# A change to a kernel

A Trainium2 kernel in raw Bass. Each change is traced through the code before it is run; then its result is given, and at the end why.

## The inputs

From the reference program:

~~~python
D_MODEL = 1024
BATCH = 1
SEQ = 256
DEPTH = 1
D_MIX = D_MODEL
MLA_HEADS = 8
MLA_NOPE = 64
MLA_ROPE = 32
MLA_V = 64
MLA_Q_RANK = 384
MLA_KV_RANK = 256
ROPE_BASE = 10000.0
MOBA_HEADS = 8
MOBA_HEAD_DIM = 64
MOBA_BLOCK = 256
MOBA_TOPK = 3
Q_BLOCK = 128
D_FF = 2816
FFN_RES = 0.5
EPS = 1e-6
NEG_INF = -1e30
IN_SPLITS = (MLA_Q_RANK, MLA_KV_RANK, MLA_ROPE,
             MOBA_HEADS * MOBA_HEAD_DIM, MOBA_HEADS * MOBA_HEAD_DIM, MOBA_HEADS * MOBA_HEAD_DIM)
D_IN = sum(IN_SPLITS)
D_CAT = MLA_HEADS * MLA_V + MOBA_HEADS * MOBA_HEAD_DIM
DEPTH_2 = 2
CHUNK = 64
N_MIXERS = 4
NORM_EPS = 1e-6
PLE_DIM = 256
SSD_D_INNER = 2 * D_MODEL
SSD_HEAD_DIM = 64
SSD_HEADS = SSD_D_INNER // SSD_HEAD_DIM
SSD_GROUPS = 4
SSD_HEADS_PER_GROUP = SSD_HEADS // SSD_GROUPS
SSD_STATE = 128
SSD_CONV = 4
SSD_CONV_DIM = SSD_D_INNER + 2 * SSD_GROUPS * SSD_STATE
SSD_IN_DIM = SSD_D_INNER + SSD_CONV_DIM + SSD_HEADS
RET_HEADS = 4
RET_QK_DIM = D_MODEL // RET_HEADS
DIFF_HEADS = 8
def setup_inputs(seed=0):
    out = dict(first_inputs(seed))
    for name, value in second_inputs(seed + 1).items():
        if name != "x":
            out[name + "_2"] = value
    return out
def setup_inputs(seed=0):
    import zlib
    import numpy as np
    out = dict(_drawn_inputs(seed))
    spreads = {}
    factors = {'ffn1_norm': 4.05,
     'mix_norm': 4.4,
     'mla_q_norm': 8.0,
     'mla_kv_norm': 8.0,
     'ffn2_norm': 5.013,
     'ffn_norm_2': 5.385,
     'ple_norm_2': 5.606,
     'ret_norm_2': 3.23}
    for name, (base, spread) in spreads.items():
        noise = np.random.default_rng([zlib.crc32(name.encode()), seed]).standard_normal(out[name].shape)
        drawn = base * np.exp(spread * noise) if base else spread * noise
        out[name] = __import__('jax').numpy.asarray(drawn.astype(out[name].dtype))
    for name, factor in factors.items():
        out[name] = (out[name] * factor).astype(out[name].dtype)
    return out
~~~

## The kernel

This version passes the check below. Parts that the changes do not touch are left out, as marked.

~~~python
from contextlib import ExitStack
import numpy as np
import concourse.bass as bass
from concourse import mybir
ALU = mybir.AluOpType
ACT = mybir.ActivationFunctionType
AX_X = mybir.AxisListType.X
F32 = mybir.dt.float32
F32R = mybir.dt.float32r
I32 = mybir.dt.int32
U32 = mybir.dt.uint32
P = 128
S = 256
NT = S // P
# ... lines 15 to 19 left out
BANK = 512
# ... lines 21 to 27 left out
NOPE, VD, HD, HEADS = 64, 64, 64, 8
QK = NOPE + ROPE
LATENT = Q_RANK + KV_RANK + ROPE
MOBA = HEADS * HD
SOFT_RING = 3
TRI = 3 * P
DI = 2048
SSD_HEADS, SSD_GROUPS, SSD_P = 32, 4, 64
HEADS_OF_GROUP = SSD_HEADS // SSD_GROUPS
SSD_RING = 4
TURN_BANKS = ((0, 1, 6, 7, 2, 3, 4, 5), (4, 5, 6, 7, 0, 1, 2, 3))
CONV_DIM = DI + 2 * SSD_GROUPS * P
# ... lines 40 to 46 stand in the diff
        Z_STEP_OF_HEAD[head] = step
        step += 1
        if step % KD == 0:
            Z_DONE_AT[head] = step // KD - 1
assert step == SSD_GROUPS * KD
SPLIT_AT_HEAD = {max(head - 4, 1): z_step // 4 for head, z_step in Z_STEP_OF_HEAD.items() if z_step % 4 == 0 and z_step >= 8}
# ... lines 53 to 64 left out
C_ID, C_TRI, C_STRI = 0, 128, 256
C_MASK = 384
C_MASKT = C_MASK + TRI
C_INV = C_MASKT + TRI
# ... lines 69 to 72 left out
R_COS = R_DECAY + RET_HEADS * TRI
# ... lines 74 to 77 left out
T_OF = {n: i for i, n in enumerate((N_FFN1, N_MIX, N_FFN2, N_SSD, N_PEER0, N_PLE0, N_RET, N_PEER1, N_PLE1))}
ROW_OF = {n: i for i, n in enumerate((N_FINAL1, N_PEER0, N_PEER1, N_FINAL))}
(E_FFN1, E_MIX, E_FFN2, E_SSD, E_RET) = range(5)
BUSY_BEFORE = {N_FFN1: 0, N_MIX: 3, N_FFN2: 3, N_SSD: 10, N_PEER0: 0, N_PEER1: 0}
WHOLE_NO = {n: i for i, n in enumerate(BUSY_BEFORE)}
TURN_BANK = 4
TILE_NO = {(n, t): NT * i + t for i, n in enumerate((N_PLE0, N_RET, N_PLE1)) for t in range(NT)}
# ... lines 85 to 108 left out
SPLIT_NO = {u: i for i, u in enumerate(SPLIT_UNITS)}
# ... lines 110 to 137 left out
def build(nc, x, pos_row, pos_col, consts_d, ret_consts_d, vecs_d, gains_d, gain_cols_d, wide_d, units_d, conv_d, pt_d, uv0, uv1, out):
    with ExitStack() as ctx:
        def sb(name, shape, dt=F32):
            return ctx.enter_context(nc.sbuf_tensor(name, shape, dt))
        def sem(name):
            return ctx.enter_context(nc.semaphore(name))
# ... lines 144 to 147 left out
        bank = [ctx.enter_context(nc.psum_tensor(f"bank{i}", [P, BANK], F32)) for i in range(8)]
# ... lines 149 to 169 left out
        ident = consts[:, C_ID:C_ID + P]
        tri = consts[:, C_TRI:C_TRI + P]
# ... lines 172 to 179 left out
        ARENA = 23808
        arena, arena_rounded = twins("arena", [P, ARENA])
        def region(offsets, name, *dims, place=arena):
            size = int(np.prod(dims))
            at = offsets[0]
            offsets[0] += size
            assert offsets[0] <= ARENA, (name, offsets[0])
            flat = place[:, at:at + size]
            if len(dims) == 1:
                return flat
            letters = "abcd"[:len(dims)]
            return flat.rearrange(f"p ({' '.join(letters)}) -> p {' '.join(letters)}",
                                  **{k: v for k, v in zip(letters[1:], dims[1:])})
        def parts(offsets, name, *dims):
            return [region(offsets, f"{name}_{part}", *dims, place=arena_rounded) for part in ("hi", "lo")]
        at = [0]
        sg = region(at, "sg", 2, 2, S)
        h_full = region(at, "h_full", 2, S)
        hT = parts(at, "hT", 2, 2, S)
# ... lines 199 to 203 left out
        cT = parts(at, "cT", 5, S)
# ... lines 205 to 213 left out
        dist = region(at, "dist", TRI)
        far = region(at, "far", TRI)
# ... lines 216 to 218 left out
        at = [at_k]
# ... lines 220 to 223 left out
        at = [at_soft]
        nbias = region([at_q], "nbias", SOFT_RING, TRI)
        sbias = region(at, "sbias", SOFT_RING, TRI)
        prob = region(at, "prob", SOFT_RING, TRI)
        probT = region(at, "probT", SOFT_RING, TRI)
# ... lines 229 to 237 left out
        at = [0]
        bc = region(at, "bc", 8, S)
        z = region(at, "z", NT, DI)
        at_xs = at[0]
        xs = region(at, "xs", NT, DI)
        xdt = region(at, "xdt", NT, DI)
        y = region(at, "y", NT, DI)
        at_conv = at[0]
# ... lines 246 to 261 stand in the diff
        rv = region(at, "rv", NT, DI)
        rgate = region(at, "rgate", NT, DI)
        ro = region(at, "ro", NT, DI)
        rot = region(at, "rot", 2, 2, 2, S)
        rsd = region(at, "rsd", 2, TRI)
        ret_consts = region(at, "ret_consts", R_END)
        decay = ret_consts[:, R_DECAY:R_DECAY + RET_HEADS * TRI].rearrange("p (h c) -> p h c", c=TRI)
        ret_cos = ret_consts[:, R_COS:R_COS + S]
        ret_sin = ret_consts[:, R_SIN:R_SIN + S]
        roT = parts([0], "roT", 16, S)
        at = [0]
        rows_uv = region(at, "rows_uv", SLOTS, 2 * D)
        pT = parts([at[0]], "pT", 2, S)
# ... lines 275 to 281 left out
        at = [0]
# ... lines 283 to 374 left out
        cum_ready = sem("cum_ready")
# ... lines 376 to 379 left out
        xs_ready = sem("xs_ready")
        z_ready = sem("z_ready")
        z_gated = sem("z_gated")
        skip_ready = sem("skip_ready")
# ... lines 384 to 389 stand in the diff
        w_used = sem("w_used")
        y_gated = sem("y_gated")
        grp_squared = sem("grp_squared")
        grp_mean = sem("grp_mean")
# ... lines 394 to 417 left out
        gather_turn = sem("gather_turn")
        dot_done = sem("dot_done")
        gelu_done = sem("gelu_done")
        diag_ready = sem("diag_ready")
# ... lines 422 to 427 stand in the diff
                eng.wait_ge(x_loaded[t], 16)
            elif n == N_SSD:
                eng.wait_ge(normed, 2 * N_FINAL1 + t + 1)
            else:
# ... lines 432 to 435 left out
        def _(sp):
# ... lines 437 to 452 left out
            for layer, first in enumerate((A_PLE0 + 1, A_PLE1 + 1)):
# ... lines 454 to 467 left out
        def _(pool):
            def gathers(layer):
                table = (uv0, uv1)[layer]
                done = layer * ROWS * TOPK
                def two_rows(pair, i):
                    for par in range(2):
                        if pair == 0 and par == 0:
                            pool.wait_ge(expert_early, layer + 1)
                        else:
                            pool.wait_ge(expert_ready, i * 2 + (layer * (ROWS + 1) + 2 * pair + par + 1))
                        for k in range(TOPK):
                            if (pair, par, k) == (0, 0, EARLY_ROWS):
                                pool.wait_ge(expert_ready, layer * (ROWS + 1) + 1)
                            slot = k % SLOTS
                            pool.wait_ge(slot_free, i * (2 * TOPK) + (done + SLOTS * layer + (2 * pair + par) * TOPK + k + 1))
# ... lines 483 to 494 left out
            for t in range(NT):
                nc.gpsimd.tensor_tensor(
                    y[:, t, :].rearrange("p (h c) -> p h c", c=SSD_P), xs[:, t, :].rearrange("p (h c) -> p h c", c=SSD_P),
                    vecs[:, V_SKIP:V_SKIP + SSD_HEADS].unsqueeze(2).to_broadcast([P, SSD_HEADS, SSD_P]),
                    ALU.mult).then_inc(skip_ready, 1)
# ... lines 500 to 516 left out
        def _(act):
            n_act = [0]
            def link(ins):
                n_act[0] += 1
                ins.then_inc(act_order, 1)
                act.wait_ge(act_order, n_act[0])
            def copy(o, i):
                return nc.scalar.activation(o, i, ACT.Copy)
            units_split = [0]
            def high_part(u, i=0):
# ... lines 527 to 530 left out
                copy(w_hi[:, no % HIGHS, :], lw[:, u % RING, :]).then_inc(hi_ready, 1)
# ... lines 532 to 543 left out
            def norm(n, ahead=0):
# ... lines 545 to 548 left out
                for t in range(NT):
# ... lines 550 to 552 left out
                    nc.scalar.activation(rt[:, t:t + 1], ss[:, t:t + 1], ACT.Sqrt, bias=eps, scale=1.0 / D).then_inc(root_ready, 1)
# ... lines 554 to 556 left out
                if n in T_OF:
                    for b in range(4):
                        act.wait_ge(turned, 4 * WHOLE_NO[n] + b + 1)
                        for e in range(2):
                            k = 2 * b + e
                            ins = nc.scalar.activation(xT[0][:, k, :], bank[TURN_BANK + b][:, e * S:(e + 1) * S], ACT.Identity,
                                                       scale=gain_col[:, T_OF[n], k:k + 1])
# ... lines 564 to 566 left out
            def root_tile(n, t):
# ... lines 568 to 570 left out
                nc.scalar.activation(rt[:, t:t + 1], ss[:, t:t + 1], ACT.Sqrt, bias=eps, scale=1.0 / D).then_inc(root_ready, 1)
# ... lines 572 to 599 left out
            def angles():
                act.wait_ge(ang_ready, 1)
                nc.scalar.activation(sin[:, :, :], ang[:, :, :], ACT.Sin)
                nc.scalar.activation(cos[:, :, :], ang[:, :, :], ACT.Sin, scale=0.5).then_inc(sin_ready, 1)
            def attention():
                multiplied(A_MIX + 3)
                copy(u1[:, 0, 0:LATENT // 2], bank[0][:, 0:LATENT // 2])
                copy(u1[:, 0, LATENT // 2:], bank[1][:, 0:LATENT // 2]).then_inc(latent_act, 1)
                for i in range(0, 4, 2):
                    multiplied(A_MIX + 3 + i + 1)
                    copy(mqkT[:, 2 * i:2 * i + 2, :], bank[4 + i][:, :].rearrange("p (k s) -> p k s", s=S)).then_inc(mqk_act, 1)
# ... lines 611 to 622 left out
                for t in range(NT):
                    copy(mv[:, t, :], bank[t][:, :]).then_inc(mv_act, 1)
                for i, n in enumerate((2, 2, 1)):
                    act.wait_ge(cT_done, i + 1)
                    copy(cT[0][:, 2 * i:2 * i + n, :], bank[2 + i][:, 0:n * S].rearrange("p (k s) -> p k s", s=S)).then_inc(cT_act, 1)
                multiplied(A_MIX + 11)
                for t in range(NT):
                    for c in range(2):
                        copy(q[:, t, 4 * c:4 * c + 4, :], bank[(5, 6, 7, 2)[2 * t + c]][:, 0:4 * QK].rearrange("p (h c) -> p h c", c=QK)).then_inc(q_act, 1)
                multiplied(A_MIX + 12)
                for t in range(NT):
                    for c in range(2):
                        src = bank[(0, 1, 3, 4)[2 * t + c]][:, :].rearrange("p (h c) -> p h c", c=NOPE + VD)
                        copy(kf[:, t, 4 * c:4 * c + 4, 0:NOPE], src[:, :, 0:NOPE]).then_inc(kv_act, 1)
                        copy(vv[:, t, 4 * c:4 * c + 4, :], src[:, :, NOPE:]).then_inc(kv_act, 1)
                for i in range(0, 8, 2):
                    act.wait_ge(qkT_done, i + 1)
                    dst = (qT, kT)[i // 4]
                    copy(dst[0:QK, 2 * (i % 4):2 * (i % 4) + 2, :], bank[i][0:QK, :].rearrange("p (h s) -> p h s", s=S)).then_inc(qkT_act, 1)
                def exps_of(g):
# ... lines 643 to 646 left out
                    nc.scalar.activation(prob[:, slot, 0:P], sbias[:, slot, 0:P], ACT.Exp, bias=nmax[:, slot, 0:1],
                                         accum_out=psum_of[:, 0, g:g + 1])
                    nc.scalar.activation(prob[:, slot, P:], sbias[:, slot, P:], ACT.Exp, bias=nmax[:, slot, 1:2],
                                         accum_out=psum_of[:, 1, g:g + 1]).then_inc(p_ready, 1)
                def probT_copy(g):
# ... lines 652 to 654 left out
                    copy(probT[:, g % SOFT_RING, :], bank[2 + g % 2][:, 0:TRI]).then_inc(pT_ready, 1)
# ... lines 656 to 661 left out
                for b in range(4):
                    act.wait_ge(catT_done, b + 1)
                    copy(xT[0][:, 2 * b:2 * b + 2, :], bank[b][:, :].rearrange("p (k s) -> p k s", s=S)).then_inc(catT_act, 1)
# ... lines 665 to 668 left out
            def group_turn(m):
                dst = (yT, roT)[m]
                for i in range(8):
                    act.wait_ge(yT_done, 8 * m + i + 1)
                    copy(dst[0][:, 2 * i:2 * i + 2, :], bank[TURN_BANKS[m][i]][:, :].rearrange("p (k s) -> p k s", s=S)).then_inc(yT_act, 1)
# ... lines 674 to 676 left out
            def ssd():
                act.wait_ge(vecs_loaded, 16)
                nc.scalar.activation(ssd_a[:, :], vecs[:, V_ALOG:V_ALOG + SSD_HEADS], ACT.Exp)
                multiplied(A_SSD + 2)
                copy(dt_turned[0:SSD_HEADS, :], bank[6][0:SSD_HEADS, 0:S]).then_inc(dt_moved, 1)
                act.wait_ge(dt_abs, 1)
                nc.scalar.activation(dts[:, 2], dts[:, 1], ACT.Exp, scale=-1.0).then_inc(dt_exp, 1)
                act.wait_ge(dt_one, 1)
                nc.scalar.activation(dts[:, 4], dts[:, 3], ACT.Ln).then_inc(dt_log, 1)
                def first_tap(i):
# ... lines 687 to 691 left out
                    for e in range(2):
                        c = 2 * i + e
                        nc.scalar.activation(conv_acc[:, i % 2, e, :], bank[i % 4][:, e * S:(e + 1) * S], ACT.Identity,
                                             bias=conv[:, c, 4:5], scale=conv[:, c, 3:4]).then_inc(conv_first, 1)
# ... lines 696 to 704 left out
                def xs_copy(i):
                    act.wait_ge(xs_done, i + 1)
                    copy(xs[:, :, 2 * P * i:2 * P * (i + 1)], bank[4 + i % 2][:, :].rearrange("p (t n) -> p t n", t=NT)).then_inc(xs_ready, 1)
                for i in range(CONV_PAIRS + 2):
                    if i < CONV_PAIRS:
                        first_tap(i)
                    if 1 <= i <= CONV_PAIRS:
# ... lines 712 to 728 stand in the diff
                    for t in range(NT):
                        copy(z[:, t, c * BANK:(c + 1) * BANK], bank[6 + t][:, :]).then_inc(z_ready, 1)
                def silu(c):
                    act.wait_ge(z_ready, NT * (c + 1))
                    for t in range(NT):
                        part = z[:, t, c * BANK:(c + 1) * BANK]
                        nc.scalar.activation(part, part, ACT.Silu).then_inc(z_gated, 1)
                def squares(g, tiles=range(NT)):
                    for t in tiles:
# ... lines 738 to 740 left out
                        nc.scalar.activation(xn[:, 0, 0:GROUP], y[:, t, g * GROUP:(g + 1) * GROUP], ACT.Square,
                                             accum_out=gss[:, t, g:g + 1]).then_inc(grp_squared, 1)
                for i in range(SSD_HEADS):
                    decay_of(i)
                    g, e = i // HEADS_OF_GROUP - 1, i % HEADS_OF_GROUP
# ... lines 746 to 754 left out
                silu(SSD_GROUPS - 1)
                squares(SSD_GROUPS - 2)
                square_root_table(N_FINAL + 1)
                for g in range(SSD_GROUPS - 1):
                    group_root(0, g)
                squares(SSD_GROUPS - 1)
                group_root(0, SSD_GROUPS - 1)
                group_turn(0)
            def retention():
                for c in range(4):
                    multiplied(A_RET + 2 * (c + 1))
                    copy(rv[:, 0, c * BANK:(c + 1) * BANK], bank[4 + 2 * (c % 2)][:, :]).then_inc(rv_act, 1)
# ... lines 767 to 789 left out
            def peer_keys(layer):
# ... lines 791 to 793 left out
                copy(wide[:, :], lw[:, first % RING, :]).then_inc(lw_used, 1)
                act.dma_start(pt_whole, pt_d[:, layer]).then_inc(pt_loaded, 16)
            def peer(layer):
                first = (A_PEER0, A_PEER1)[layer]
                def queries(i):
# ... lines 799 to 801 left out
                    copy(pqT[:, i % 2], bank[4 + i % 2][:, :].rearrange("p (k s) -> p k s", s=S)).then_inc(pq_act, 1)
                def scores(i):
                    act.wait_ge(score_done, 8 * layer + i + 1)
                    src = bank[6 + i % 2][:, :].rearrange("p (t k) -> p t k", t=NT)
                    for t in ((slice(0, NT),) if i < 7 else (slice(0, 1), slice(1, 2))):
                        dst = score[:, 0:ROWS, :].rearrange("p (t r) k -> p t r k", t=NT)[:, t, i, :]
                        copy(dst, src[:, t, :]).then_inc(score_act, 1)
# ... lines 809 to 818 left out
                def beside(slot):
# ... lines 820 to 826 left out
                    if slot == PROJ_AT - 8:
                        split((A_PLE0, A_PLE1)[layer] + 1)
                        act.wait_ge(pt_loaded, 16 * (layer + 1))
                        copy(pT[0], pt_whole).then_inc(pT_high, 1)
# ... lines 831 to 911 left out
        def _(dve):
            n_dve = [0]
            V = nc.vector
            def link(ins):
                n_dve[0] += 1
                ins.then_inc(dve_order, 1)
                dve.wait_ge(dve_order, n_dve[0])
            units_split = [0]
            def low_part(u, i=0):
                no = SPLIT_NO[u]
                dve.wait_ge(hi_ready, i * 12 + (no + 1))
                V.tensor_tensor(w_lo[:, u % RING, :], lw[:, u % RING, :], w_hi[:, no % HIGHS, :].bitcast(F32),
                                ALU.subtract).then_inc(lo_ready, 1)
# ... lines 925 to 981 left out
            def add_to_h(sources, scale=None, last=True):
                for i, (b, t, c) in enumerate(sources):
                    part = h[:, t, c:c + BANK]
# ... lines 985 to 996 left out
            def ffn(f):
                first = (A_FFN1, A_FFN2)[f]
                def hidden(j, i=0):
# ... lines 1000 to 1009 left out
                    V.tensor_tensor(hT[1][:, j % 2], h_full[:, :, :], hT[0][:, j % 2].bitcast(F32), ALU.subtract).then_inc(hT_ready, 1)
# ... lines 1011 to 1024 left out
            def positions():
# ... lines 1026 to 1032 left out
                spans = ((0, 0, P), (1, P, S))
# ... lines 1034 to 1042 left out
                parts = (6.25, 0.03125, 31.0 / 16384.0)
# ... lines 1044 to 1063 left out
            def attention():
# ... lines 1065 to 1081 left out
                for i, n in enumerate((2, 2, 1)):
                    dve.wait_ge(cT_act, i + 1)
                    low_of(cT, slice(2 * i, 2 * i + n), bank[2 + i][:, 0:n * S]).then_inc(cT_dve, 1)
                kr = Q_RANK + KV_RANK
                link(rope(u1[:, :, kr:kr + HALF], u1[:, :, kr + HALF:], [P, NT, HALF]))
                for t in range(NT):
                    V.tensor_copy(kf[:, t, :, NOPE:], u1[:, t, kr:].unsqueeze(1).to_broadcast([P, HEADS, ROPE])).then_inc(k_built, 1)
# ... lines 1089 to 1096 left out
                def normalise(m):
                    heads = slice(m * HEADS, (m + 1) * HEADS)
# ... lines 1099 to 1106 left out
                for g in range(2 * HEADS):
                    bias = mask
# ... lines 1109 to 1111 left out
                    if g >= HEADS:
                        bias = nbias[:, g % SOFT_RING, :]
# ... lines 1114 to 1117 left out
                    scale = float(np.float32(QK ** -0.5)) if g < HEADS else HD ** -0.5
                    slot = g % SOFT_RING
                    V.scalar_tensor_tensor(sbias[:, slot, :], bank[g % 2][:, 0:TRI], scale, bias, ALU.mult, ALU.add).then_inc(s_read, 1)
# ... lines 1121 to 1126 left out
                for b in range(4):
                    dve.wait_ge(catT_act, b + 1)
                    low_of(xT, slice(2 * b, 2 * b + 2), bank[b][:, :]).then_inc(catT_dve, 1)
# ... lines 1130 to 1133 left out
            def group_mean(m, g):
                dve.wait_ge(grp_squared, 8 * m + 2 * (g + 1))
                V.tensor_scalar(gms[:, :, g:g + 1], gss[:, :, g:g + 1], 1.0 / GROUP, EPS, ALU.mult, ALU.add).then_inc(grp_mean, 1)
            def group_norm(m, g, src, gate):
# ... lines 1138 to 1141 left out
                for t in range(NT):
                    part = src[:, t, g * GROUP:(g + 1) * GROUP]
                    ins = V.scalar_tensor_tensor(part, part, grs[:, t, g:g + 1], wide[:, g * GROUP:(g + 1) * GROUP], ALU.mult, ALU.mult)
                    if gate is not None:
                        link(ins)
                        ins = V.tensor_tensor(part, part, gate[:, t, g * GROUP:(g + 1) * GROUP], ALU.mult)
                    ins.then_inc(grp_ready, 1)
            def group_out(m, src, gate=None):
                dst = (yT, roT)[m]
                def low(g):
                    for i in (2 * g, 2 * g + 1):
                        dve.wait_ge(yT_act, 8 * m + i + 1)
                        low_of(dst, slice(2 * i, 2 * i + 2), bank[TURN_BANKS[m][i]][:, :]).then_inc(yT_dve, 1)
                for g in range(4):
# ... lines 1156 to 1158 left out
                    if g == 0 and m == 0:
                        group_mean(0, SSD_GROUPS - 1)
                    if g >= 1:
                        low(g - 1)
                    if g == 2:
                        split((A_PEER0, A_PEER1)[m] - 8 + HIGHS)
                low(3)
# ... lines 1166 to 1168 left out
            def ssd():
                raw, mag, e, one, log, rest, inv, dt, ncum, a = (dts[:, i] for i in range(10))
# ... lines 1171 to 1173 left out
                for t in range(NT):
                    link(V.tensor_tensor(raw[:, t, :], bank[7][:, t * SSD_HEADS:(t + 1) * SSD_HEADS], vecs[:, V_DTB:V_DTB + SSD_HEADS], ALU.add))
# ... lines 1176 to 1179 left out
                link(V.scalar_tensor_tensor(rest, one, -1.0, e, ALU.add, ALU.subtract))
                link(V.reciprocal(inv, one))
                link(V.tensor_tensor(rest, rest, inv, ALU.mult))
                dve.wait_ge(dt_log, 1)
                link(V.tensor_tensor(rest, log, rest, ALU.subtract))
                link(V.scalar_tensor_tensor(dt, raw, 0.0, rest, ALU.max, ALU.add))
                V.scalar_tensor_tensor(a, dt, -1.0, ssd_a[:, :].unsqueeze(1).to_broadcast([P, NT, SSD_HEADS]), ALU.mult, ALU.mult).then_inc(a_ready, 1)
                def cums():
# ... lines 1188 to 1201 stand in the diff
                    split(A_SSD + 1 + i + 1 + AHEAD)
                    dve.wait_ge(conv_first, 2 * (i + 1))
                    for tap in range(1, 4):
                        for e2 in range(2):
                            c = 2 * i + e2
                            acc = conv_acc[:, i % 2, e2, tap:]
                            ins = V.scalar_tensor_tensor(acc, bank[i % 4][:, e2 * S:(e2 + 1) * S - tap], conv[:, c, 3 - tap:4 - tap], acc,
                                                         ALU.mult, ALU.add)
                        if tap < 3:
                            link(ins)
                    ins.then_inc(conv_done, 1)
# ... lines 1213 to 1222 stand in the diff
                    if g == 0:
                        dve.wait_ge(skip_ready, NT)
                    for t in tiles:
                        part = y[:, t, g * GROUP:(g + 1) * GROUP]
                        link(V.tensor_tensor(part, bank[2 + 2 * (g % 2) + t][:, :], part, ALU.add))
                        V.tensor_tensor(part, part, z[:, t, g * GROUP:(g + 1) * GROUP], ALU.mult).then_inc(y_gated, 1)
# ... lines 1229 to 1238 stand in the diff
                    if g >= 0 and e in (6, 7):
                        gate_y(g, (e - 6,))
                    if g >= 1 and e == 5:
                        group_mean(0, g - 1)
                group_mean(0, SSD_GROUPS - 2)
                gate_y(SSD_GROUPS - 1)
                group_out(0, y)
            def retention():
# ... lines 1247 to 1250 left out
                for i in range(8):
# ... lines 1252 to 1254 left out
                    V.tensor_tensor(by_cos, src, ret_cos.unsqueeze(1).to_broadcast([P, 2, S]), ALU.mult)
                    link(V.tensor_tensor(by_sin, src, ret_sin.unsqueeze(1).to_broadcast([P, 2, S]), ALU.mult))
                    dst = (rqT, rkT)[i // 4]
                    V.tensor_tensor(dst[:, 2 * (i % 4), :], by_cos[:, 0, :], by_sin[:, 1, :], ALU.subtract)
                    V.tensor_tensor(dst[:, 2 * (i % 4) + 1, :], by_sin[:, 0, :], by_cos[:, 1, :], ALU.add).then_inc(rotated, 1)
                for i in range(RET_HEADS):
# ... lines 1261 to 1263 left out
                    V.tensor_tensor(rsd[:, i % 2, :], bank[4 + i % 2][:, 0:TRI], decay[:, i, :], ALU.mult).then_inc(rsd_ready, 1)
# ... lines 1265 to 1277 left out
            def peer(layer):
# ... lines 1279 to 1285 left out
                def sums(of, n):
                    half = n // EARLY_ROWS
                    shape = [P, half, n, EARLY_ROWS]
                    return V.tensor_tensor(of[:, 0:n * n].rearrange("p (c a b) -> p c a b", c=half, a=n),
                                           top_v[:, 0, 0:n].unsqueeze(1).unsqueeze(3).to_broadcast(shape),
                                           top_v[:, 1, 0:n].rearrange("p (c b) -> p c b", c=half).unsqueeze(2).to_broadcast(shape), ALU.add)
# ... lines 1292 to 1294 left out
                def first_pick():
                    flat = [cand[:, i].rearrange("p a b -> p (a b)") for i in range(2)]
                    whole, early, late = slice(0, TOPK), slice(0, EARLY_ROWS), slice(EARLY_ROWS, TOPK)
                    def experts(at, n):
# ... lines 1299 to 1301 left out
                        for c, marks in enumerate((iota, iota_pos)):
                            ins = V.tensor_tensor(hot[:, c, at, 0:n], sel_f[:, c, at].unsqueeze(2).to_broadcast(shape),
                                                  marks[:, 0:n].unsqueeze(1).to_broadcast(shape), ALU.is_equal)
                        link(ins)
                        for c in range(2):
                            ins = V.tensor_tensor(hot[:, c, at, 0:n], hot[:, c, at, 0:n],
                                                  top_f[:, c, 0:n].unsqueeze(1).to_broadcast(shape), ALU.mult)
# ... lines 1309 to 1409 left out
                def beside(slot):
# ... lines 1411 to 1415 left out
                    if slot == PROJ_AT - 5:
                        dve.wait_ge(pT_high, layer + 1)
                        V.tensor_tensor(pT[1], pt_whole, pT[0].bitcast(F32), ALU.subtract).then_inc(pT_low, 1)
# ... lines 1419 to 1457 left out
            def ple(layer):
                n, first = (N_PLE0, N_PLE1)[layer], (A_PLE0, A_PLE1)[layer] + 1
                def gated(c, t):
                    part = slice(c * BANK, (c + 1) * BANK)
# ... lines 1462 to 1503 left out
        def _(pe):
            unit = [0]
            def mm(o, lhsT, rhs, start, stop, **more):
                return nc.tensor.matmul(o, lhsT, rhs, start=start, stop=stop, **more)
# ... lines 1508 to 1524 left out
            def both(parts, *at):
# ... lines 1526 to 1641 left out
            def attention():
# ... lines 1643 to 1682 left out
                def scores(g):
# ... lines 1684 to 1687 left out
                    mm(bank[g % 2][:, P:TRI], qh[:, P:S], kh[:, :], True, True).then_inc(s_done, 1)
                def turn(g):
# ... lines 1690 to 1692 left out
                    for b in range(3):
                        ins = nc.tensor.transpose(bank[2 + g % 2][:, b * P:(b + 1) * P], prob[:, g % SOFT_RING, b * P:(b + 1) * P], ident)
                    ins.then_inc(pT_done, 1)
                def values(g):
# ... lines 1697 to 1700 left out
                    mm(o[0], probT[:, g % SOFT_RING, 0:P], v[0], True, True)
                    mm(o[1], probT[:, g % SOFT_RING, P:2 * P], v[0], True, False)
                    mm(o[1], probT[:, g % SOFT_RING, 2 * P:], v[1], False, True).then_inc(pv_done, 1)
# ... lines 1704 to 1710 left out
                for b in range(4):
                    if b % 2 == 0:
                        pe.wait_ge(attn_ready, b + 2)
                    for k in range(2):
                        for t in range(NT):
                            ins = nc.tensor.transpose(bank[b][:, k * S + t * P:k * S + (t + 1) * P], attn[:, t, (2 * b + k) * P:(2 * b + k + 1) * P], ident)
# ... lines 1717 to 1720 left out
            def group_out(m, src, srcT):
                def turn(g):
# ... lines 1723 to 1726 left out
                    for i in (2 * g, 2 * g + 1):
                        for k in range(2):
                            for t in range(NT):
                                ins = nc.tensor.transpose(bank[TURN_BANKS[m][i]][:, k * S + t * P:k * S + (t + 1) * P], src[:, t, (2 * i + k) * P:(2 * i + k + 1) * P], ident)
                        ins.then_inc(yT_done, 1)
                if m == 0:
                    pe.wait_ge(e_ready, SSD_HEADS)
# ... lines 1734 to 1738 left out
                for c in range(2):
                    steps = row_steps([(bank[TURN_BANKS[m][2 * c + t]][:, :], t, 0, BANK) for t in range(NT)], srcT, (4, 4, 4, 4), BANK, c == 1)
                    if c == 0:
                        for g in (2, 3):
                            for _ in range(4):
                                next(steps)
                            turn(g)
                    for _ in steps:
                        pass
            def ssd():
                def steps():
                    w = [a[:, 0:KD * SSD_HEADS].rearrange("p (k n) -> p k n", k=KD) for a in next_unit()]
                    for k in range(KD):
                        ins = product(bank[6][0:SSD_HEADS, 0:S], both(w, ALL, k, ALL), both(xT, ALL, k, ALL), k == 0, k == KD - 1)
                    ins.then_inc(lw_used, 1)
                    pe.wait_ge(dt_moved, 1)
                    for t in range(NT):
                        ins = nc.tensor.transpose(bank[7][:, t * SSD_HEADS:(t + 1) * SSD_HEADS], dt_turned[0:SSD_HEADS, t * P:(t + 1) * P],
                                                  ident[0:SSD_HEADS, 0:SSD_HEADS])
                    ins.then_inc(dt_back, 1)
                def cums():
                    pe.wait_ge(a_ready, 1)
                    a = dts[:, 9]
                    for t in range(NT):
# ... lines 1763 to 1769 stand in the diff
                    if i >= 2:
                        pe.wait_ge(xs_ready, i - 1)
                    for t in range(NT):
                        for e in range(2):
                            ins = nc.tensor.transpose(bank[4 + i % 2][:, (2 * t + e) * P:(2 * t + e + 1) * P],
                                                      conv_out[:, i % 2, e, t * P:(t + 1) * P], ident)
# ... lines 1776 to 1785 left out
                        xs_turn(i - 2)
                def gates():
                    for c in range(SSD_GROUPS):
                        if c >= 1:
                            pe.wait_ge(z_ready, NT * c)
# ... lines 1791 to 1834 stand in the diff
                turn_tile(N_RET, 0)
                for c in range(4):
                    if c >= 2:
                        pe.wait_ge(rv_act, c - 1)
                        pe.wait_ge(rv_dve, c - 1)
# ... lines 1840 to 1851 left out
                def scores(i):
                    if i >= 2:
                        pe.wait_ge(rsd_ready, i - 1)
                    for a, n in ((0, S), (P, P)):
                        o = bank[4 + i % 2][:, 2 * a:2 * a + n]
                        for e in range(2):
                            ins = mm(o, rkT[:, 2 * i + e, a:a + P], rqT[:, 2 * i + e, a:], e == 0, e == 1)
                    ins.then_inc(rs_done, 1)
                def outputs(i):
                    pe.wait_ge(rsd_ready, i + 1)
                    if i >= 1:
                        pe.wait_ge(ro_ready, NT * i)
                    o = [bank[6 + t][:, :] for t in range(NT)]
                    v = [rv[:, t, i * RET_V:(i + 1) * RET_V] for t in range(NT)]
                    mm(o[0], rsd[:, i % 2, 0:P], v[0], True, True)
                    mm(o[1], rsd[:, i % 2, P:S], v[0], True, False)
                    mm(o[1], rsd[:, i % 2, S:], v[1], False, True).then_inc(ro_done, 1)
                for i in range(RET_HEADS):
# ... lines 1870 to 1873 left out
                    for _ in range(4):
                        next(steps)
                    outputs(i)
                    for _ in steps:
                        pass
                group_out(1, ro, roT)
            def peer_start(n):
                wait_h(pe, n, NT - 1)
                for b in range(4):
                    ins = mm(bank[b][:, :], zeros, consts[:, 0:BANK], True, True)
                    ins.then_inc(slot_free, SLOTS // 4)
            def peer(layer):
                def scores(i):
# ... lines 1887 to 1889 left out
                    for t in range(NT):
                        for c in range(2):
                            ins = mm(bank[6 + i % 2][:, (2 * t + c) * KEYS:(2 * t + c + 1) * KEYS], pqT[:, i % 2, c, t * P:(t + 1) * P],
# ... lines 1893 to 1960 left out
def blocks(w, first, last, step, kts):
    k_tiles = np.asarray(w).reshape(-1, P, w.shape[-1])
    for a in range(first, last, step):
        k = 0
        for n in kts:
            part = k_tiles[k:k + n, :, a:a + step].transpose(1, 0, 2).reshape(P, -1)
# ... lines 1967 to 2037 left out
~~~

## The check

Each version is built for the chip and then run in the instruction-level simulator with its race detector on. The run must end, and the outputs must be finite and agree with the reference within bounds. A version can fail by a data race, a semaphore race, a deadlock, NaN or inf, wrong values, a read of memory that it has not written, or a refusal by the build. The simulator fills memory that was never written with NaN and refuses most reads of bytes that still belong to an earlier tile. The race detector takes semaphore waits and drains, with what follows from them, as order. Queue order serves between TensorE's matmuls and transposes, except in the row-tile case below; on another engine it does not order a compute instruction's write after an earlier compute instruction's read, whatever the distance. It also counts as data races, when nothing orders them, two engines on one PSUM bank and 32-partition quadrant, reads included; two matmuls from different row tiles of one tiling mode into one bank and quadrant; and two Pool instructions in which different Q7 cores both read or both write the same 16 partitions, the cores being counted from each operand's start partition. A wait on an engine's compute instruction covers its earlier compute instructions. Most reads of SBUF or PSUM bytes last written under another tensor's name are refused, padding included.

## Change 1, to the kernel above

~~~diff
--- before.py
+++ after.py
@@ -40,7 +40,8 @@
 CONV_PAIRS = CONV_DIM // (2 * P)
 X_PAIRS = DI // (2 * P)
 GROUP = DI // SSD_GROUPS
-Z_EARLY = 4
+Z_EARLY = 5
+SSD_LAG = 3
 Z_STEP_OF_HEAD, Z_DONE_AT, step = {}, {}, Z_EARLY
 for head in range(SSD_HEADS):
     if step < SSD_GROUPS * KD and head - 1 not in Z_DONE_AT:
@@ -246,16 +247,20 @@
         conv_acc = region(at, "conv_acc", 2, 2, S)
         conv_out = region(at, "conv_out", 2, 2, S)
         cb = region(at, "cb", SSD_GROUPS, TRI)
-        cumT = parts(at, "cumT", TRI)
+        cumT = region(at, "cumT", S, place=arena_rounded)
+        picks = region(at, "picks", SSD_HEADS, place=arena_rounded)
         one_hot = region(at, "one_hot", P, place=arena_rounded)
         later = region(at, "later", P, place=arena_rounded)
         dts = region(at, "dts", 10, NT, SSD_HEADS)
         suffix = region(at, "suffix", SSD_HEADS)
+        to_end = region(at, "to_end", SSD_HEADS)
+        from_start = region(at, "from_start", SSD_HEADS)
         ssd_a = region(at, "ssd_a", SSD_HEADS)
         dt_turned = region([0], "dt_turned", S)
         ee = region([0], "ee", SSD_RING, TRI)
         ww = region([at_conv], "ww", SSD_RING, TRI)
         yT = parts([at_xs], "yT", 16, S)
+        xend, carried = xs[:, 0, :], xs[:, 1, :]
         at = [0]
         rqk = region(at, "rqk", 16, S)
         rqT, rkT = rqk[:, 0:8, :], rqk[:, 8:16, :]
@@ -384,6 +389,10 @@
         xdt_ready = sem("xdt_ready")
         cb_done = sem("cb_done")
         cb_ready = sem("cb_ready")
+        decays_ready = sem("decays_ready")
+        xend_ready = sem("xend_ready")
+        carry_done = sem("carry_done")
+        carry_added = sem("carry_added")
         seg_done = sem("seg_done")
         e_ready = sem("e_ready")
         w_ready = sem("w_ready")
@@ -422,6 +431,8 @@
         pg_ready = sem("pg_ready")
         pT_high = sem("pT_high")
         pT_low = sem("pT_low")
+        def seg_of(i):
+            return bank[i // 2 % 2][:, i % 2 * S:(i % 2 + 1) * S]
         block = ctx.enter_context(nc.Block())
         def wait_h(eng, n, t):
             if n == N_FFN1:
@@ -712,17 +723,18 @@
                         conv_silu(i - 1)
                     if 2 <= i < X_PAIRS + 2:
                         xs_copy(i - 2)
+                act.wait_ge(cum_ready, 1)
+                nc.scalar.activation(to_end, suffix, ACT.Exp)
+                nc.scalar.activation(from_start, dts[:, 8, 1], ACT.Exp, scale=-1.0).then_inc(decays_ready, 1)
                 for g in range(SSD_GROUPS):
                     act.wait_ge(cb_done, g + 1)
                     copy(cb[:, g, :], bank[2 + g][:, 0:TRI]).then_inc(cb_ready, 1)
                 def decay_of(i):
                     act.wait_ge(seg_done, i + 1)
-                    if i == 0:
-                        act.wait_ge(cum_ready, 1)
                     if i >= SSD_RING:
                         act.wait_ge(w_ready, i - SSD_RING + 1)
-                    for b, bias in enumerate((dts[:, 8, 0, i:i + 1], suffix[:, i:i + 1], dts[:, 8, 1, i:i + 1])):
-                        ins = nc.scalar.activation(ee[:, i % SSD_RING, b * P:(b + 1) * P], bank[i % 2][:, b * P:(b + 1) * P], ACT.Exp, bias=bias)
+                    for b, bias in enumerate((dts[:, 8, 0, i:i + 1], dts[:, 8, 1, i:i + 1])):
+                        ins = nc.scalar.activation(ee[:, i % SSD_RING, b * P:(b + 1) * P], seg_of(i)[:, b * P:(b + 1) * P], ACT.Exp, bias=bias)
                     ins.then_inc(e_ready, 1)
                 def gate(c):
                     act.wait_ge(lw_used, A_SSD + 1 + CONV_PAIRS + 2 * (c + 1))
@@ -1188,14 +1200,10 @@
                     dve.wait_ge(cum_done, 1)
                     V.tensor_scalar(ncum, bank[7][:, 0:NT * SSD_HEADS].rearrange("p (t h) -> p t h", t=NT), -1.0, None, ALU.mult)
                     V.tensor_copy(suffix[:, :], bank[7][:, 64:96])
-                    hi, lo = (a[0:SSD_HEADS] for a in cumT)
-                    spans = ((slice(0, S), bank[7][0:SSD_HEADS, P:P + S]), (slice(S, TRI), bank[7][0:SSD_HEADS, 2 * P:P + S]))
-                    for to, sums in spans:
-                        ins = V.tensor_copy(hi[:, to], sums)
-                    link(ins)
-                    for to, sums in spans:
-                        ins = V.tensor_tensor(lo[:, to], sums, hi[:, to].bitcast(F32), ALU.subtract)
-                    ins.then_inc(cum_ready, 1)
+                    both, low = slice(0, 2 * SSD_HEADS), slice(SSD_HEADS, 2 * SSD_HEADS)
+                    link(V.tensor_copy(cumT[both], bank[7][both, P:P + S]))
+                    V.tensor_tensor(cumT[low], bank[7][low, P:P + S], cumT[low].bitcast(F32), ALU.subtract).then_inc(cum_ready, 1)
+                V.tensor_tensor(picks, ident[:, 0:SSD_HEADS], ident[:, SSD_HEADS:2 * SSD_HEADS], ALU.add)
                 V.tensor_copy(one_hot, ident)
                 V.tensor_copy(later, maskT[:, 0:P])
                 for i in range(CONV_PAIRS):
@@ -1213,10 +1221,25 @@
                     if i == 4:
                         cums()
                 dve.wait_ge(xs_ready, X_PAIRS)
+                def by_head(a):
+                    return a.rearrange("p (h c) -> p h c", c=SSD_P)
                 for t in range(NT):
-                    V.tensor_tensor(xdt[:, t, :].rearrange("p (h c) -> p h c", c=SSD_P), xs[:, t, :].rearrange("p (h c) -> p h c", c=SSD_P),
-                                    dt[:, t, :].unsqueeze(2).to_broadcast([P, SSD_HEADS, SSD_P]), ALU.mult).then_inc(xdt_ready, 1)
+                    V.tensor_tensor(by_head(xdt[:, t, :]), by_head(xs[:, t, :]), dt[:, t, :].unsqueeze(2).to_broadcast([P, SSD_HEADS, SSD_P]),
+                                    ALU.mult).then_inc(xdt_ready, 1)
                 split(A_SSD + 1 + CONV_PAIRS + AHEAD)
+                dve.wait_ge(decays_ready, 1)
+                dve.wait_ge(xdt_ready, 1)
+                dve.wait_ge(skip_ready, 1)
+                V.tensor_tensor(by_head(xend), by_head(xdt[:, 0, :]), to_end.unsqueeze(2).to_broadcast([P, SSD_HEADS, SSD_P]),
+                                ALU.mult).then_inc(xend_ready, 1)
+                def carry(g):
+                    part = slice(g * GROUP, (g + 1) * GROUP)
+                    heads = slice(g * HEADS_OF_GROUP, (g + 1) * HEADS_OF_GROUP)
+                    dve.wait_ge(carry_done, g + 1)
+                    dve.wait_ge(skip_ready, NT)
+                    link(V.tensor_tensor(by_head(carried[:, part]), by_head(bank[2 + g][:, :]),
+                                         from_start[:, heads].unsqueeze(2).to_broadcast([P, HEADS_OF_GROUP, SSD_P]), ALU.mult))
+                    V.tensor_tensor(y[:, 1, part], y[:, 1, part], carried[:, part], ALU.add).then_inc(carry_added, 1)
                 def gate_y(g, tiles=range(NT)):
                     dve.wait_ge(w_used, HEADS_OF_GROUP * (g + 1))
                     dve.wait_ge(z_gated, NT * (g + 1))
@@ -1229,10 +1252,14 @@
                 for i in range(SSD_HEADS):
                     if i == 0:
                         dve.wait_ge(cb_ready, SSD_GROUPS)
+                    if i < SSD_GROUPS:
+                        carry(i)
                     dve.wait_ge(e_ready, i + 1)
                     if i >= SSD_RING:
                         dve.wait_ge(w_used, i - SSD_RING + 1)
-                    V.tensor_tensor(ww[:, i % SSD_RING, :], ee[:, i % SSD_RING, :], cb[:, i // HEADS_OF_GROUP, :], ALU.mult).then_inc(w_ready, 1)
+                    V.tensor_tensor(ww[:, i % SSD_RING, 0:S].rearrange("p (b c) -> p b c", c=P),
+                                    ee[:, i % SSD_RING, 0:S].rearrange("p (b c) -> p b c", c=P),
+                                    cb[:, i // HEADS_OF_GROUP, :].rearrange("p (b c) -> p b c", c=P)[:, 0:3:2, :], ALU.mult).then_inc(w_ready, 1)
                     if i in SPLIT_AT_HEAD:
                         split(A_SSD + 1 + CONV_PAIRS + SPLIT_AT_HEAD[i] + 1)
                     g, e = i // HEADS_OF_GROUP - 1, i % HEADS_OF_GROUP
@@ -1763,7 +1790,8 @@
                         mm(bank[7][:, t * SSD_HEADS:(t + 1) * SSD_HEADS], tri, a[:, t, :], True, True)
                     mm(bank[7][:, 64:96], stri, a[:, 0, :], True, True)
                     for t in range(NT):
-                        ins = mm(bank[7][0:SSD_HEADS, (t + 1) * P:(t + 2) * P], a[:, t, :], tri, True, True)
+                        for copy in range(2):
+                            ins = mm(bank[7][copy * SSD_HEADS:(copy + 1) * SSD_HEADS, (t + 1) * P:(t + 2) * P], a[:, t, :], tri, True, True)
                     ins.then_inc(cum_done, 1)
                 def xs_turn(i):
                     pe.wait_ge(conv_act, i + 1)
@@ -1791,44 +1819,45 @@
                         yield from row_steps([(bank[6 + t][:, :], t, 0, BANK) for t in range(NT)], xT, (4, 4), BANK)
                 gate_steps = gates()
                 pe.wait_ge(cum_ready, 1)
-                for _ in range(Z_EARLY):
+                for _ in range(Z_EARLY - 1):
                     next(gate_steps)
                 pe.wait_ge(conv_act, CONV_PAIRS)
                 pe.wait_ge(xs_ready, X_PAIRS)
-                pe.wait_ge(cum_ready, 1)
                 for g in range(SSD_GROUPS):
                     B, C = bc[:, g, :], bc[:, SSD_GROUPS + g, :]
                     mm(bank[2 + g][:, 0:S], B[:, 0:P], C, True, True)
                     mm(bank[2 + g][:, S:TRI], B[:, P:S], C[:, P:S], True, True).then_inc(cb_done, 1)
+                next(gate_steps)
                 pe.wait_ge(cb_ready, SSD_GROUPS)
+                pe.wait_ge(xend_ready, 1)
+                for g in range(SSD_GROUPS):
+                    mm(bank[2 + g][:, :], cb[:, g, P:2 * P], xend[:, g * GROUP:(g + 1) * GROUP], True, True).then_inc(carry_done, 1)
                 pe.wait_ge(xdt_ready, NT)
                 def segments(i):
-                    if i >= 2:
-                        pe.wait_ge(e_ready, i - 1)
-                    o = bank[i % 2]
-                    head = one_hot[0:SSD_HEADS, i:i + 1].to_broadcast([SSD_HEADS, P])
-                    for part in range(2):
-                        mm(o[:, 0:TRI], head, cumT[part][0:SSD_HEADS, :], part == 0, False)
-                    mm(o[:, :].rearrange("p (a c) -> p a c", c=S)[:, :, 0:P], one_hot, later.unsqueeze(1).to_broadcast([P, 2, P]),
+                    if i >= 4:
+                        pe.wait_ge(e_ready, i - 3)
+                    o = seg_of(i)
+                    mm(o, picks[0:2 * SSD_HEADS, i:i + 1].to_broadcast([2 * SSD_HEADS, P]), cumT[0:2 * SSD_HEADS, :], True, False)
+                    mm(o.rearrange("p (a c) -> p a c", c=P), one_hot, later.unsqueeze(1).to_broadcast([P, 2, P]),
                        False, True).then_inc(seg_done, 1)
                 def outputs(i):
                     g, e = i // HEADS_OF_GROUP, i % HEADS_OF_GROUP
                     pe.wait_ge(w_ready, i + 1)
+                    if e == 0 and g < 2:
+                        pe.wait_ge(carry_added, 2 * (g + 1))
                     if e == 0 and g >= 2:
                         pe.wait_ge(y_gated, 2 * (g - 1))
                     o = [bank[2 + 2 * (g % 2) + t][:, e * SSD_P:(e + 1) * SSD_P] for t in range(NT)]
                     v = [xdt[:, t, i * SSD_P:(i + 1) * SSD_P] for t in range(NT)]
                     mm(o[0], ww[:, i % SSD_RING, 0:P], v[0], True, True)
-                    mm(o[1], ww[:, i % SSD_RING, P:S], v[0], True, False)
-                    ins = mm(o[1], ww[:, i % SSD_RING, S:], v[1], False, True)
-                    ins.then_inc(w_used, 1)
-                for i in range(SSD_HEADS + 2):
+                    mm(o[1], ww[:, i % SSD_RING, P:S], v[1], True, True).then_inc(w_used, 1)
+                for i in range(SSD_HEADS + SSD_LAG):
                     if i < SSD_HEADS:
                         segments(i)
                     if i in Z_STEP_OF_HEAD:
                         next(gate_steps)
-                    if i >= 2:
-                        outputs(i - 2)
+                    if i >= SSD_LAG:
+                        outputs(i - SSD_LAG)
                 assert next(gate_steps, None) is None
                 group_out(0, y, yT)
             def retention():
~~~

### Trace

1. Hunks in diff order.
- `Z_EARLY` goes from 4 to 5 and `SSD_LAG = 3` is new.
- Arena: `cumT` becomes one [P, 256] region. `picks`, `to_end` and `from_start` are new. `xend, carried = xs[:, 0, :], xs[:, 1, :]` are views of `xs`.
- Semaphores `decays_ready`, `xend_ready`, `carry_done` and `carry_added` are new.
- `seg_of(i)` returns `bank[i // 2 % 2][:, i % 2 * S:(i % 2 + 1) * S]`.
- ACT: two exps feed `to_end` and `from_start`. `decay_of` makes two exps per head and reads `seg_of(i)`.
- DVE: `cumT` is built over partitions 0:64 and `picks` is built. `xend` and `carry(g)` are new, and `ww` takes 256 columns.
- PE: `cums` writes partitions 0:32 and 32:64 of bank 7. Carry matmuls write banks 2..5. `segments` uses `seg_of`, `outputs` waits for `carry_added`, and the lag is 3.

2. Space. `cumT` gives up 768 columns; 256 + 32 + 32 + 32 = 352 are added. This layout shrinks, so no sum is needed.

3. `cums` and the stacked halves. PE writes `a[:, t, :]` against `tri` to partitions 0:32 and 32:64, columns 128:384 of bank 7. Every one has K = 128, so there are no differing row tiles, and nothing accumulates. DVE waits `cum_done`, copies rows 0:64, links, then rewrites rows 32:64 as sums minus the rounded value. Both inputs and the output start at partition 32, with one input in PSUM, which is legal. Rows 0:32 hold the high part and rows 32:64 the low.
`picks` is ident columns 0:32 plus columns 32:64, so column i is one at rows i and i+32. The K = 64 product therefore returns high plus low of head i. All 64 rows are written, and PE's `xdt_ready` wait covers `picks`, which is earlier on DVE. The values hold.

4. Is the algebra of the carry right? `suffix` is the strict later sum of `a` in tile 0 (`stri`), and `from_start` is exp of minus `dts[:, 8, 1]`, the inclusive sum in tile 1. Their product is the decay of the off-diagonal block. `cb[:, g, P:2 * P]` is [tile-0 row, tile-1 column], which as lhsT gives tile-1 rows against `xend` columns of group g. Output is [128, 512], one bank. `ww` picks blocks 0 and 2 of `cb` by `[:, 0:3:2, :]`, which are the two diagonal blocks. The values agree.

5. Does `xend` overwrite `xs[:, 0]` too soon? Its readers are the Pool skip product and the t=0 `xdt` product. DVE waits `skip_ready` 1 and `xdt_ready` 1 first. `carried` overwrites `xs[:, 1]` after `skip_ready` NT. The DVE read for `xdt` t=1 is older than the `xend` instruction; PE waits `xend_ready` and increments `carry_done`, which DVE waits for. A wait on an engine's compute instruction covers its earlier compute instructions, so the read is done. `to_end`, `from_start` and `suffix` sit behind `decays_ready` and `cum_ready`.

6. Could the carry wait in a circle? ACT's decays need only `cum_ready`. PE's carry needs `cb_ready` 4 and `xend_ready` 1, both upstream of heads. PE runs segments 0..3 before `outputs(0)`, which needs `carry_added` 2. DVE adds the second at i = 1, after `e_ready` 1, which needs only segment 0. `outputs(8)` needs `carry_added` 4, given at i = 3. No cycle in the printed lines. The unit waits inside `row_steps` and the splits near lines 746 to 754 are left out.

7. Banks 2..5 between engines. The carry matmuls follow `cb_ready` 4, so ACT has finished reading. `carry(g)` reads bank 2+g after `carry_done` g+1. `outputs(0)` writes banks 2 and 3 after `carry_added` 2, `outputs(8)` writes 4 and 5 after 4. That increment sits on the add after the linked PSUM read, so the read is covered.

8. Now banks 0 and 1. Heads map as follows: i = 0 to bank 0 columns 0:256, i = 1 to bank 0 columns 256:512, i = 2 and 3 to the halves of bank 1, i = 4 and 5 to bank 0 again. The old code put consecutive heads in different banks and waited `e_ready` i−1, which ended the reads of head i−2 before the same bank was written.
New wait: `if i >= 4: pe.wait_ge(e_ready, i - 3)`. It protects only the bytes of head i−4. Is the other half of the bank being read meanwhile?
First trip: PE issues `segments(0)`, with `seg_done` 1. ACT's `decay_of(0)` waits `act.wait_ge(seg_done, i + 1)` = 1 and reads bank 0, all 128 partitions. PE goes to `segments(1)` with no `e_ready` wait and no `outputs`, since 1 < `SSD_LAG`. It writes bank 0 columns 256:512, all quadrants. A gate step between them, if any, is not shown to wait for `e_ready`.

9. Does any wait order these two? ACT would have to wait `seg_done` 2 before reading head 0, or PE `e_ready` 1 before writing head 1. Neither stands in the printed lines.
Middle trip: `segments(5)` writes bank 0's upper half after `e_ready` 2 and, through `outputs(1)`, `w_ready` 2. `decay_of(4)` reads bank 0's lower half once `seg_done` is 5. PE does not know that head 4 was exponentiated, so head 4's read is unordered with head 5's write.
`segments(4)` waits `e_ready` 1, and through `outputs(0)` `w_ready` 1, while head 1's read of bank 0's upper half may still run.
Last pair: `segments(31)` writes bank 1's upper half with `e_ready` 28 known, against `decay_of(30)` reading the lower half.
The Trainium skill's PSUM page states that a TensorE write and a ScalarE access in one bank and quadrant collide even at disjoint columns, and that ordering must be by bank and quadrant. The check counts this as a data race. The suspicion stands.

10. Values inside that bank: `segments(1)`'s `start` clears bits over all of bank 0, but head 0's two-matmul group was already complete in PE order. No wrong sum arises from the flags, so the fault is the collision alone.

11. Remaining places. `ee` at offset 0 lies over `bc`; ACT writes it after `seg_done` 1, which follows PE's last read of `bc`. `ww` reuse waits `w_used` i−3. `one_hot` and `later` keep their writers. Their K = 128 product and the K = 64 product both start at row 0, so they are not different row tiles.

12. Weighing. Space, carry values, and the ordering of `xend`, `carried` and banks 2..5 all close. The half-bank ring of `seg_of` leaves TensorE writes and ScalarE reads of one bank unordered on nearly every head, beginning with heads 0 and 1. No printed fault comes earlier, and no build rule is broken. The forecast is a data race in PSUM bank 0.

Verdict before the run: it fails with a data race (chance of passing: 4 in 100).

### Result

The version failed with a data race.

~~~text
PsumBankConflict: PSUM bank conflict (core 0): Activation READ(bank0) and the earlier PE WRITE(bank0) both use PSUM bank 0, partitions 0-31, and nothing orders them: the earlier instruction is PE instruction #4091 and engine Activation is only synchronized with PE instructions through #4083.
Prior Instruction I-12130 :  PE Matmult out=[dt.float32@bank0_set+256:[[512, 128], [1, 256]]] in=[dt.float32r@arena_rounded_set+22432:[[23808, 128], [0, 2], [1, 128]], dt.float32r@arena_rounded_set+22304:[[23808, 128], [1, 128]]] start_tensor_calc=False stop_tensor_calc=True tile_size=(128, 128) tile_position=(0, 0)  update:S[seg_done]++1
Current Instruction I-1837 : ACT Activation wait:S[seg_done]>=1 out=[dt.float32@arena_set:[[23808, 128], [1, 128]]] in=[dt.float32@bank0_set:[[512, 128], [1, 128]], dt.float32@arena_set+23072:[[23808, 128], [1, 1]], 1, 0] func=ActivationFunctionType.Exp 
~~~

## Trying a fix

Steps 8 and 9 found it: the message's PE write at `bank0_set+256`, #4091, is head 1's last segment matmul; Activation's head 0 read is synchronized only through #4083. Alternating banks, with `e_ready` i-1 awaited, orders each write after the previous read of its bank.

~~~diff
--- before.py
+++ after.py
@@ -433,5 +433,5 @@
         pT_low = sem("pT_low")
         def seg_of(i):
-            return bank[i // 2 % 2][:, i % 2 * S:(i % 2 + 1) * S]
+            return bank[i % 2][:, 0:S]
         block = ctx.enter_context(nc.Block())
         def wait_h(eng, n, t):
@@ -1835,6 +1835,6 @@
                 pe.wait_ge(xdt_ready, NT)
                 def segments(i):
-                    if i >= 4:
-                        pe.wait_ge(e_ready, i - 3)
+                    if i >= 2:
+                        pe.wait_ge(e_ready, i - 1)
                     o = seg_of(i)
                     mm(o, picks[0:2 * SSD_HEADS, i:i + 1].to_broadcast([2 * SSD_HEADS, P]), cumT[0:2 * SSD_HEADS, :], True, False)
~~~

Head i now writes its bank only after both exps of head i-2, and its own read follows `seg_done`, so PE and Activation never share bank 0 or 1 unordered. The wait asks nothing of heads beyond i-2, so `SSD_LAG` 3 should close no circle. The carry path, the stacked `cumT` and the 256-column `ww` stay. A second fault in the later carry and output steps, or in left-out head-loop lines, remains possible but seems less likely than a pass. Chance of passing: 87 in 100.

The patched version passed the check.

The run confirms in the simulator (the patched version was not run on a chip) that one head per bank, with `e_ready` i-1, closes the race, and that no second fault shows. It cures the fault. It gives up the four half-bank slots of `seg_of`: PE may prepare two heads ahead of the exps instead of four. `SSD_LAG`, the carry, `picks` and the 256-column `ww` stay. No printed place needs the same mending.

## Why change 1 failed

The check's statement and the Trainium skill's PSUM page both order engines by bank and quadrant, disjoint columns included. Before the change, `bank[i % 2]` with `e_ready` i-1 kept each head's write behind the last read of its bank. A chip can meet the fault as well, where the two accesses overlap in time: that page reports `PSUM_COLLISION`, with colliding reads mostly returning wrong data. This kernel on a chip: not run.

The trace in hindsight. Steps 8 and 9 decided it, and their counts hold: `segments(4)` has `e_ready` 1, `segments(5)` has `e_ready` 2 and, through `outputs(1)`, `w_ready` 2; `segments(31)` has `e_ready` 28. The freed columns of step 2, 768 against 352, also hold. Steps 6 and 8 lean on left-out lines: the unit waits in `row_steps`, the splits, and gate steps that might wait. The failing run settles the gate doubt for the first pair. The patched version keeps the carry, `xend`, `picks` and banks 2..5 code, so those closures stand in the simulator.

To carry over. When a PSUM ring is repacked so that two items share a bank, check every pair of accesses by two engines to one bank and 32-partition quadrant, whichever columns they touch: in each pair one access must be ordered after the other. Here either the reader must wait for the neighbouring item's write, or that write must wait for the read.
